# A change to a kernel

A Trainium2 kernel in Tile. Each change is traced through the code before it is run; then its result is given, and at the end why.

## The inputs

From the reference program:

~~~python
D_MODEL = 2048
BATCH = 1
SEQ = 256
DEPTH = 1
PLE_DIM = 256
D_MIX = D_MODEL
MLSTM_HEADS = 4
MLSTM_HEAD_DIM = (D_MIX // 2) // MLSTM_HEADS
MLSTM_WIDTH = MLSTM_HEADS * MLSTM_HEAD_DIM
MLSTM_CHUNK = 64
FOX_HEADS = 8
FOX_HEAD_DIM = (D_MIX - MLSTM_WIDTH) // FOX_HEADS
FOX_WIDTH = FOX_HEADS * FOX_HEAD_DIM
FOX_BLOCK = 128
D_FF = ((8 * D_MODEL // 3 + 255) // 256) * 256
CONV_WIDTH = 3
EPS = 1e-6
IN_SIZES = (MLSTM_WIDTH, MLSTM_WIDTH, MLSTM_WIDTH, MLSTM_WIDTH, MLSTM_HEADS, MLSTM_HEADS,
            FOX_WIDTH, FOX_WIDTH, FOX_WIDTH, FOX_HEADS)
IN_TOTAL = sum(IN_SIZES)
kernel_name = "hymba_style_mlstm_fox_convffn_ple"
_drawn_inputs = setup_inputs
def setup_inputs(seed: int = 0) -> dict:
    key = jax.random.key(seed)
    ks = jax.random.split(key, 20)
    nrm = jax.random.normal
    f32 = jnp.float32
    x = nrm(ks[0], (BATCH, SEQ, D_MODEL), f32)
    p = nrm(ks[1], (DEPTH, BATCH, SEQ, PLE_DIM), f32)
    mix_norm_g = 1.0 + 0.02 * nrm(ks[2], (DEPTH, D_MODEL), f32)
    w_in = nrm(ks[3], (DEPTH, D_MODEL, IN_TOTAL), f32) * D_MODEL ** -0.5
    m_i_bias = 0.1 * nrm(ks[4], (DEPTH, MLSTM_HEADS), f32)
    m_f_bias = jnp.linspace(3.0, 6.0, MLSTM_HEADS, dtype=f32)[None, :] + 0.01 * nrm(ks[5], (DEPTH, MLSTM_HEADS), f32)
    mlstm_gate_bias = jnp.concatenate([m_i_bias, m_f_bias], axis=-1)
    mlstm_out_g = 1.0 + 0.02 * nrm(ks[6], (DEPTH, MLSTM_WIDTH), f32)
    fox_q_g = 1.0 + 0.02 * nrm(ks[7], (DEPTH, FOX_HEAD_DIM), f32)
    fox_k_g = 1.0 + 0.02 * nrm(ks[8], (DEPTH, FOX_HEAD_DIM), f32)
    fox_f_bias = jnp.linspace(1.0, 5.0, FOX_HEADS, dtype=f32)[None, :] + 0.01 * nrm(ks[9], (DEPTH, FOX_HEADS), f32)
    w_out = nrm(ks[10], (DEPTH, D_MIX, D_MODEL), f32) * D_MIX ** -0.5
    ffn_norm_g = 1.0 + 0.02 * nrm(ks[11], (DEPTH, D_MODEL), f32)
    w_up = nrm(ks[12], (DEPTH, D_MODEL, 2 * D_FF), f32) * D_MODEL ** -0.5
    conv_w = nrm(ks[13], (DEPTH, CONV_WIDTH, D_FF), f32) * CONV_WIDTH ** -0.5
    conv_b = 0.02 * nrm(ks[14], (DEPTH, D_FF), f32)
    w_down = nrm(ks[15], (DEPTH, D_FF, D_MODEL), f32) * D_FF ** -0.5
    ple_norm_g = 1.0 + 0.02 * nrm(ks[16], (DEPTH, D_MODEL), f32)
    w_ple_gate = nrm(ks[17], (DEPTH, D_MODEL, D_MODEL), f32) * D_MODEL ** -0.5
    w_ple_proj = nrm(ks[18], (DEPTH, PLE_DIM, D_MODEL), f32) * PLE_DIM ** -0.5
    return {"x": x, "p": p, "mix_norm_g": mix_norm_g, "w_in": w_in,
            "mlstm_gate_bias": mlstm_gate_bias, "mlstm_out_g": mlstm_out_g,
            "fox_q_g": fox_q_g, "fox_k_g": fox_k_g, "fox_f_bias": fox_f_bias,
            "w_out": w_out, "ffn_norm_g": ffn_norm_g, "w_up": w_up, "conv_w": conv_w,
            "conv_b": conv_b, "w_down": w_down, "ple_norm_g": ple_norm_g,
            "w_ple_gate": w_ple_gate, "w_ple_proj": w_ple_proj}
def setup_inputs(seed=0):
    import zlib
    import numpy as np
    out = dict(_drawn_inputs(seed))
    spreads = {}
    factors = {'mlstm_out_g': 7.57,
     'fox_q_g': 8.0,
     'fox_k_g': 8.0,
     'ffn_norm_g': 4.192,
     'conv_b': 5.95,
     'ple_norm_g': 8.0}
    for name, (base, spread) in spreads.items():
        noise = np.random.default_rng([zlib.crc32(name.encode()), seed]).standard_normal(out[name].shape)
        drawn = base * np.exp(spread * noise) if base else spread * noise
        out[name] = __import__('jax').numpy.asarray(drawn.astype(out[name].dtype))
    for name, factor in factors.items():
        out[name] = (out[name] * factor).astype(out[name].dtype)
    return out
~~~

## The kernel

This version passes the check below. Parts that the changes do not touch are left out, as marked.

~~~python
from collections import deque
from contextlib import ExitStack
import concourse.bass as bass
import concourse.tile as tile
from concourse import mybir
from concourse._compat import with_exitstack
from concourse.masks import make_identity
F32 = mybir.dt.float32
F32R = mybir.dt.float32r
AF = mybir.ActivationFunctionType
ALU = mybir.AluOpType
AX = mybir.AxisListType
P = 128
S = 256
NT = S // P
D = 2048
KD = D // P
# ... lines 18 to 20 left out
FF = 5632
KF = FF // P
EPS = 1e-6
BIG = 1e30
C_MQ, C_MK, C_MV, C_MO, C_MI = 0, 1024, 2048, 3072, 4096
FOX_GROUPS = (512, 512, 416, 416, 408, 416, 408)
GATED = 1032
# ... lines 28 to 35 stand in the diff
    ctx: ExitStack,
    tc: tile.TileContext,
    x, p, mix_norm_g, w_in, mlstm_gate_bias, mlstm_out_g, fox_q_g, fox_k_g, fox_f_bias,
    w_out, ffn_norm_g, w_up, conv_w, conv_b, w_down, ple_norm_g, w_ple_gate, w_ple_proj,
    out,
):
    nc = tc.nc
    act, dve, pe, pool = nc.scalar, nc.vector, nc.tensor, nc.gpsimd
    cp = ctx.enter_context(tc.tile_pool(name="const", bufs=1))
    sm = ctx.enter_context(tc.tile_pool(name="small", bufs=1))
    bp = ctx.enter_context(tc.tile_pool(name="big", bufs=1))
    wp = ctx.enter_context(tc.tile_pool(name="w", bufs=3))
    ps = ctx.enter_context(tc.tile_pool(name="ps", bufs=4, space=bass.MemoryType.PSUM))
    def bank(tag, name):
        return ps.tile([P, 512], F32, tag=tag, name=name)
    def f32(ap):
        return ap.bitcast(F32)
# ... lines 53 to 55 left out
    pool.memset(bp.tile([P, PAD], F32, name="pad")[:, 0:1], 0.0)
    xs = bp.tile([P, NT, D], F32, name="xs")
# ... lines 58 to 60 left out
    warm = bank("mm", "warm")
    for _ in range(9):
        pe.matmul(warm[:, :P], ones, ones, start=True, stop=True)
    ident = cp.tile([P, P], F32, name="ident")
    make_identity(nc, ident)
# ... lines 66 to 68 left out
    for lo, n, src in (
        (0, 16, ffn_norm_g), (16, 16, ple_norm_g), (32, 8, mlstm_out_g), (40, 1, fox_q_g), (41, 1, fox_k_g),
    ):
        pool.dma_start(out=vrows[lo : lo + n, :], in_=src[0].rearrange("(k c) -> k c", c=P))
# ... lines 73 to 77 left out
    g_mix = cp.tile([P, 16], F32, name="g_mix")
    g_ffn, g_ple, g_ml = vT[:, 0:16], vT[:, 16:32], vT[:, 32:40]
    g_fq, g_fk = vT[:, 40:41], vT[:, 41:42]
    def gains(dst, rows, n):
        bk = bank("aux", "gT")
        pe.transpose(bk[:, :n], rows, ident[:n, :n])
# ... lines 84 to 112 stand in the diff
        hi, lo = dst[..., 0:256], dst[..., 256:512]
        if scale is None:
            act.copy(hi, src)
            dve.tensor_sub(lo, src, f32(hi))
        else:
            act.activation(hi, src, AF.Copy, scale=scale)
            dve.scalar_tensor_tensor(out=lo, in0=src, scalar=scale, in1=f32(hi),
                                     op0=ALU.mult, op1=ALU.subtract)
    def transpose_x(dst, k0, g):
        for k in (k0, k0 + 1):
            bk = bank("aux", f"xT{k}")
            for t in range(NT):
                pe.transpose(bk[:, t * P : (t + 1) * P], xs[:, t, k * P : (k + 1) * P], ident)
            split_T(dst[:, k, :], bk[:, 0:256], scale=g[:, k : k + 1])
    def sumsq(ssq, c, n):
        for t in range(NT):
            junk = sm.tile([P, 512], F32, tag="junk", name="junk")[:, :n]
            act.activation(junk, xs[:, t, c * n : (c + 1) * n], AF.Square, accum_out=ssq[:, t, c : c + 1])
    def rsqrt_mean(dst, src, n):
        w = src.shape[1]
        v = sm.tile([P, 16], F32, tag="rs_v", name="rs_v", bufs=2)
        dve.tensor_scalar(v[:, :w], src, 1.0 / n, EPS, op0=ALU.mult, op1=ALU.add)
        pool.tensor_tensor(out=dst, in0=v[:, :w], in1=neghalf[:, :w], op=ALU.pow)
    def rstd_of(ssq, name):
        tot = sm.tile([P, NT], F32, name=f"tot_{name}")
        dve.tensor_reduce(out=tot, in_=ssq, axis=AX.X, op=ALU.add)
        r = sm.tile([P, NT], F32, name=f"rstd_{name}")
        rsqrt_mean(r, tot, D)
        return r
    last = {}
    def traced():
        return nc.cur_bb.bb.instructions[-1]
    side = deque()
    turn = [0]
    def pull(n):
        while n > 0 and side:
            turn[0] ^= 1
            job = side[min(turn[0], len(side) - 1)]
            try:
                next(job)
# ... lines 153 to 192 stand in the diff
    def token_group(w, korder, actT, c0, n, finish, tag="mm", prep=None, load=None, slots=10 ** 6):
        st = {}
        blocks = []
        kb = min(BLK // n, 2 * len(korder))
        starts = [(k0, kb) for k0 in korder[:: kb // 2]]
        if load is not None:
            starts = [(0, 1), (1, 1)] + starts[1:]
        for bi, (k0, kb) in enumerate(starts):
            def fn(hi, lo, bi=bi, k0=k0):
                if bi == 0:
                    st["b"] = [bank(tag, f"tg{t}") for t in range(NT)]
                for t in range(NT):
                    o = st["b"][t][:, :n]
                    for i in range(hi.shape[1]):
                        a = actT()[:, (k0 + i) % slots, :]
                        ah, al = a[:, t * P : (t + 1) * P], a[:, 256 + t * P : 256 + (t + 1) * P]
                        first = bi == 0 and i == 0
                        last = bi == len(starts) - 1 and i == hi.shape[1] - 1
                        pe.matmul(o, ah, hi[:, i, :], start=first, stop=False)
                        pe.matmul(o, ah, lo[:, i, :], start=False, stop=False)
# ... lines 213 to 222 stand in the diff
    def new_aT(name):
        aT["cur"] = apool.tile([P, KD, 512], F32R, tag="aT", name=name)
        return aT["cur"]
    all_k = list(range(0, KD, 2))
    with tc.tile_pool(name="mix", bufs=1) as mp:
        catT = mp.tile([P, KD, 512], F32R, name="catT")
        tri = mp.tile([P, P], F32, name="tri")
# ... lines 230 to 232 left out
        mk_q = mp.tile([P, 3 * P], F32, name="mk_q")
        mk_k = mp.tile([P, 3 * P], F32, name="mk_k")
# ... lines 235 to 242 left out
        r1 = {}
        def load_x(k0):
            cols = slice(k0 * P, (k0 + 2) * P)
            nc.sync.dma_start(out=xs[:, :, cols], in_=xv[:, :, cols])
        def rows():
            for _ in range(4):
# ... lines 249 to 251 left out
        def prep_x(k0):
            transpose_x(hT, k0, g_mix)
            if k0 >= 4:
                with tc.issue_after(last["hi"]):
                    sumsq(ssq1, k0 // 2 - 2, 256)
            if k0 == KD - 2:
                sumsq(ssq1, 6, 256)
                sumsq(ssq1, 7, 256)
                r1["t"] = rstd_of(ssq1, "mix")
                side.append(rows())
        def zbuf():
            return mp.tile([P, NT * GATED], F32, tag="zb", name="zb", bufs=3)
        z = {}
        gates = sm.tile([P, NT, 16], F32, name="gates")
        def evac(dst, c0, n, func=AF.Copy):
            def f(t, b):
                act.activation(dst()[:, t, c0 : c0 + n], b[:, :n], func, scale=r1["t"][:, t : t + 1])
            return f
        def get(name):
            def f():
                if name not in z:
                    z[name] = zbuf()[:, 0:2048].rearrange("p (t c) -> p t c", t=NT)
                return z[name]
            return f
        def after(f, *jobs):
            def h(t, b):
                f(t, b)
                if t == NT - 1:
# ... lines 280 to 286 stand in the diff
                                ("fv", 2056, 1024), ("ff", 3080, 8)):
                i, j = max(c0, a0), min(c1, a0 + n)
                if i >= j:
                    continue
                if name == "mi":
                    dst = lambda t: gates[:, t, 0:8]
                elif name == "ff":
                    dst = lambda t: gates[:, t, 8:16]
                else:
                    def dst(t, name=name, i=i - a0, j=j - a0, c=(a0 - 8) // 512 % 2):
                        if name not in z:
# ... lines 298 to 304 stand in the diff
            def f(t, b):
                for i, j, dst in parts:
                    act.activation(dst(t), b[:, i:j], AF.Copy, scale=r1["t"][:, t : t + 1])
            return f
# ... lines 309 to 315 stand in the diff
                        for f in range(4):
                            junk = sm.tile([P, 512], F32, tag="junk", name="junk")[:, :FD]
                            act.activation(junk, zz[:, c, t, f * FD : (f + 1) * FD], AF.Square,
                                           accum_out=ss[:, c, t, f : f + 1])
                        yield
                r = sm.tile([P, NT * FH], F32, name=f"r_{name}")
                rsqrt_mean(r, ss.rearrange("p c t f -> p (c t f)"), FD)
                yield
                for c in range(2):
                    v = zz[:, c].rearrange("p t (f d) -> p (t f) d", f=4)
                    dve.tensor_mul(v, v, r[:, c * 8 : (c + 1) * 8].unsqueeze(2).broadcast_to([P, 8, FD]))
                    yield
                    T = mp.tile([P, 1536], F32, tag="wt", name="fsq")[:, :1024].rearrange(
                        "p (j g r) -> p j g r", j=4, g=8)
                    dve.transpose(T.rearrange("p j g r -> p g j r"), v.rearrange("p g (j r) -> p g j r", j=4))
                    yield
                    yield from squares(v, T)
                    if name == "fq":
                        act.activation(v, v, AF.Copy, scale=g_fqk)
                ready.add(name)
            side.append(gen())
        def squares(dst, T, per=1):
            n = 0
            for i in range(4):
                for j in range(4):
                    nc.sync.dma_start(out=dst[32 * j : 32 * j + 32, :, 32 * i : 32 * i + 32],
                                      in_=T[32 * i : 32 * i + 32, j])
# ... lines 343 to 346 left out
        def gate_math():
            def gen():
# ... lines 349 to 357 left out
                dve.scalar_tensor_tensor(out=t[0], in0=t[3], scalar=-1.0, in1=t[1], op0=ALU.add, op1=ALU.subtract)
# ... lines 359 to 365 left out
                bk = bank("aux", "Fp")
                pe.matmul(bk[:, 0:12], tri, lf[:, 0, :], start=True, stop=True)
                pe.matmul(bk[:, 12:24], tri, lf[:, 1, :], start=True, stop=False)
                pe.matmul(bk[:, 12:24], ones, lf[:, 0, :], start=False, stop=True)
                Fs = sm.tile([P, NT, 12], F32, name="Fs")
                dve.tensor_copy(Fs, bk[:, 0:24].rearrange("p (t c) -> p t c", t=NT))
# ... lines 372 to 375 left out
                bk = bank("aux", "aFp")
                for tt in range(NT):
                    pe.transpose(bk[:12, tt * P : (tt + 1) * P], aF[:, tt, :], ident)
                aFT = mp.tile([12, S], F32, name="aFT")
                dve.tensor_copy(aFT, bk[:12, :S])
# ... lines 381 to 384 left out
                M = mp.tile([4, S], F32, name="M")
# ... lines 386 to 389 left out
                bk = bank("aux", "Mp")
                for tt in range(NT):
                    pe.transpose(bk[:, tt * 4 : (tt + 1) * 4], M[:, tt * P : (tt + 1) * P], ident[:4, :4])
                m = sm.tile([P, NT, 4], F32, name="m")
                dve.tensor_add(m, Fs[:, :, 0:4], bk[:, 0:8].rearrange("p (t c) -> p t c", t=NT))
                em = sm.tile([P, NT, 4], F32, name="em")
                act.activation(em, m, AF.Exp, scale=-1.0)
                g.update(Fs=Fs, aF=aF, rows=rows, em=em)
                yield
            side.append(gen())
        def row_bcast(tag, h, bufs):
            v = mp.tile([P, 2, 384], F32, tag=tag, name=tag, bufs=bufs)
# ... lines 402 to 404 left out
        def fox_heads():
# ... lines 406 to 408 left out
            def first():
                while "em" not in g:
                    yield
                yield
                for h0 in (0, 2, 4):
                    fetch(h0)
                    yield
            side.append(first())
# ... lines 417 to 423 stand in the diff
                for h0 in pairs:
                    while h0 not in bias:
                        yield
                    for _ in range(3):
                        yield
                    L = bias[h0]
                    for e in range(2):
                        h, B = h0 + e, L[:, e]
                        dve.scalar_tensor_tensor(out=B[:, 0:128], in0=B[:, 0:128], scalar=Fs[:, 0, 4 + h : 5 + h],
                                                 in1=mk_q[:, 0:128], op0=ALU.subtract, op1=ALU.add)
                        dve.scalar_tensor_tensor(out=B[:, 128:384], in0=B[:, 128:384], scalar=Fs[:, 1, 4 + h : 5 + h],
                                                 in1=mk_q[:, 128:384], op0=ALU.subtract, op1=ALU.add)
                    yield
                    mn = sm.tile([P, 2, NT], F32, tag="mn", name="mn", bufs=2)
                    for e in range(2):
                        c, f = divmod(h0 + e, 4)
                        hs = slice(f * FD, (f + 1) * FD)
                        sb = bank("aux", "sc")
                        pe.matmul(sb[:, 0:128], zq[:, c, 0, hs], zk[:, c, 0, hs], start=True, stop=True)
                        pe.matmul(sb[:, 128:384], zq[:, c, 1, hs], zk[:, c, :, hs], start=True, stop=True)
                        dve.scalar_tensor_tensor(out=L[:, e], in0=sb[:, 0:384], scalar=-scale, in1=L[:, e],
                                                 op0=ALU.mult, op1=ALU.add)
# ... lines 446 to 448 left out
                    rs = sm.tile([P, 2, NT], F32, tag="rs", name="rs", bufs=2)
                    for e in range(2):
                        for t, sl in ((0, slice(0, 128)), (1, slice(128, 384))):
                            act.activation(L[:, e, sl], L[:, e, sl], AF.Exp, scale=-1.0, bias=mn[:, e, t : t + 1],
                                           accum_out=rs[:, e, t : t + 1])
                    rr = sm.tile([P, 2, NT], F32, tag="rr", name="rr", bufs=2)
                    yield
                    dve.reciprocal(rr, rs)
                    for e in range(2):
                        for t, sl in ((0, slice(0, 128)), (1, slice(128, 384))):
                            dve.tensor_scalar_mul(L[:, e, sl], L[:, e, sl], rr[:, e, t : t + 1])
                    yield
                    for e in range(2):
                        pt = bank("aux", "pt")
                        for c in range(3):
                            pe.transpose(pt[:, c * P : (c + 1) * P], L[:, e, c * P : (c + 1) * P], ident)
                        act.copy(L[:, e], pt[:, 0:384])
                        yield
                    ob = bank("aux", "ob")
                    for e in range(2):
                        h, o = h0 + e, ob[:, e * 256 : (e + 1) * 256]
                        hs = slice(h * FD, (h + 1) * FD)
# ... lines 471 to 480 left out
        def qk_evac(name, grp, done=None):
            def f(t, b):
                key = name, grp
                if t == 0:
                    qkT[key] = mp.tile([P, 4, NT, P], F32, name=f"{name}T{grp}")
                    qkT["sq", key] = mp.tile([P, 1536], F32, tag="wt", name="sq")[:, :1024].rearrange(
                        "p (j f t r) -> p j f t r", j=4, f=4, t=NT)
                T = qkT["sq", key]
                zz = mp.tile([P, 512], F32, tag="qk", name="zz", bufs=2)
                act.activation(zz, b, AF.Copy, scale=r1["t"][:, t : t + 1])
                dve.transpose(T[:, :, :, t].rearrange("p j f r -> p f j r"), zz.rearrange("p (f j c) -> p f j c", f=4, j=4))
                if t == NT - 1:
                    side.appendleft(spread(qkT[key], T, done))
# ... lines 494 to 571 left out
        def mlstm_gate(heads):
            def gen():
                zo, zv = z["mo"], z["mv"]
                for h in heads:
                    while h not in ha:
                        yield
                    bk = bank("aux", "hap")
# ... lines 579 to 590 left out
        def mv_evac(grp):
            def f(t, b):
                if "mv" not in z:
                    z["mv"] = zbuf().rearrange("p (t c) -> p t c", t=NT)
                    ov = z["mv"].rearrange("p t (h c) -> p t h c", h=MH)[:, :, :, 256:257]
                    pool.memset(ov, 1.0)
                dst = z["mv"][:, t, grp * 516 : (grp + 1) * 516].rearrange("p (h c) -> p h c", h=2)
                act.activation(dst[:, :, 0:256], b.rearrange("p (h c) -> p h c", h=2), AF.Copy,
                               scale=r1["t"][:, t : t + 1])
            return f
        blocks = []
        def add(c0, n, finish, **kw):
            blocks.extend(token_group(w_in, all_k, lambda: hT, c0, n, finish, **kw))
        c0 = 0
# ... lines 605 to 616 left out
        for c in range(2):
            f = evac(get("mo"), c * 512, 512, AF.Sigmoid)
            jobs = [lambda c=c: mlstm_gate((2 * c, 2 * c + 1))] + ([lambda: load_conv(mp)] if c == 1 else [])
            add(C_MO + c * 512, 512, after(f, *jobs))
        ssq2 = sm.tile([P, NT, 4], F32, name="ssq2")
        def resid(c, ssq, dst, gain, room, nt):
            st = {}
            def f(t, b):
                xc = xs[:, t, c * 512 : (c + 1) * 512]
                dve.tensor_add(xc, b, xc)
                if c < nt:
                    if t == 0:
                        st["T"], st["Y"] = room()
                    dve.transpose(st["T"][:, :, 4 * t : 4 * t + 4].rearrange("p j f r -> p f j r"),
                                  xc.rearrange("p (f j r) -> p f j r", f=4, j=4))
                if t == NT - 1:
                    if c < nt:
                        side.append(turned(c, st["T"], st["Y"], dst, gain))
                    else:
                        for k0 in (c * 4, c * 4 + 2):
                            transpose_x(dst(), k0, gain)
                    sumsq(ssq, c, 512)
            return f
        def turned(c, T, Y, dst, gain):
            for n in range(16):
                i, j = divmod(n, 4)
                nc.sync.dma_start(out=Y[32 * j : 32 * j + 32, :, 32 * i : 32 * i + 32], in_=T[32 * i : 32 * i + 32, j])
                yield
            for _ in range(4):
                yield
            for f in range(4):
                k = 4 * c + f
                hi, lo = (dst()[:, k, e * 256 : (e + 1) * 256].rearrange("p (t q) -> p t q", t=NT) for e in range(2))
                src = Y.rearrange("p (t f) q -> p t f q", t=NT)[:, :, f]
                act.activation(hi, src, AF.Copy, scale=gain[:, k : k + 1])
                dve.scalar_tensor_tensor(out=lo, in0=src, scalar=gain[:, k : k + 1], in1=f32(hi),
# ... lines 653 to 655 left out
        def zb_room():
            v = mp.tile([P, NT * GATED], F32, tag="zb", name="turn", bufs=3)
            return (v[:, 0:1024].rearrange("p (j g r) -> p j g r", j=4, g=8),
                    v[:, 1024:2048].rearrange("p (g q) -> p g q", g=8))
        kcat = all_k[4:] + all_k[:4]
        x2T = {}
        def get_x2T():
            if "t" not in x2T:
                x2T["t"] = new_aT("x2T")
            return x2T["t"]
# ... lines 666 to 678 stand in the diff
            pool.memset(h, 0.0)
        sq = {}
        def up_evac(q, ag):
            def f(t, b):
                if ag == 0 and t == 0:
                    sq[q] = fp.tile([P, 2, 4, NT, 4, 32], F32, tag="sq", name="sq")
                z = fp.tile([P, 512], F32, tag="z", name="z", bufs=3)
                act.activation(z, b, AF.Copy, scale=rstd2[:, t : t + 1])
                dve.transpose(sq[q][:, ag, :, t].rearrange("p j f r -> p f j r"),
                              z.rearrange("p (f j c) -> p f j c", f=4, j=4))
                if ag == 1 and t == NT - 1:
                    side.append(ffn_job(q))
            return f
        def ffn_job(q):
            T = sq.pop(q)
            Y = fp.tile([P, 2, 4, NT, 4, 32], F32, tag="Y", name="Y")
            for i in range(4):
                for j in range(4):
                    nc.sync.dma_start(out=Y[32 * j : 32 * j + 32, :, i], in_=T[32 * i : 32 * i + 32, :, j])
# ... lines 698 to 701 left out
            a, g = Y[:, 0], Y[:, 1]
            taps = [cT[:, 44 * w + 4 * q : 44 * w + 4 * q + 4] for w in range(4)]
            c = fp.tile([P, 4, NT, 4, 32], F32, tag="c", name="c")
            H = halo[q % 2]
            E = fp.tile([P, 4, NT, 4, 2], F32, tag="E", name="E", bufs=2)
            e1 = fp.tile([P, 8, 4], F32, tag="e1", name="e1", bufs=2)
# ... lines 708 to 714 left out
            pool.tensor_tensor(out=Em[..., 0], in0=Em[..., 0], in1=e1, op=ALU.add)
            am, cm = (v.rearrange("p i t f r -> p (i t) f r") for v in (a, c))
            for f in range(4):
                act.activation(cm[:, :, f], am[:, :, f], AF.Identity, scale=taps[2][:, f : f + 1],
                               bias=taps[3][:, f : f + 1])
                for d in (1, 2):
                    dve.scalar_tensor_tensor(out=cm[:, :, f, d:32], in0=am[:, :, f, 0 : 32 - d],
                                             scalar=taps[2 - d][:, f : f + 1], in1=cm[:, :, f, d:32],
                                             op0=ALU.mult, op1=ALU.add)
# ... lines 724 to 727 left out
            cf = c.rearrange("p i t f r -> p (i t f r)")
            act.activation(cf, cf, AF.Gelu)
            yield
            u = a.rearrange("p i t f r -> p (i t f r)").rearrange("p (f t i r) -> p f t i r", f=4, t=NT, i=4)
            for f in range(4):
                dve.tensor_mul(u[:, f], c[:, :, :, f].rearrange("p i t r -> p t i r"),
                               g[:, :, :, f].rearrange("p i t r -> p t i r"))
            yield
# ... lines 736 to 776 stand in the diff
        def gate_done(c0, n, last):
            def f(t, b):
                if "r" not in r3:
                    r3["r"] = rstd_of(ssq3, "ple")
                sg = fp.tile([P, 512], F32, tag="z", name="sg", bufs=3)[:, :n]
                w = n // 2 if last and t == NT - 1 else n
                for c in range(0, n, w):
                    sc = sg[:, c : c + w]
                    act.activation(sc, b[:, c : c + w], AF.Sigmoid, scale=r3["r"][:, t : t + 1])
                    dve.tensor_mul(sc, sc, pj[t][:, c : c + w])
                    dve.tensor_add(sc, sc, xs[:, t, c0 + c : c0 + c + w])
                    q = act if last and t == NT - 1 and c else nc.sync
# ... lines 789 to 795 stand in the diff
        'fox_f_bias', 'w_out', 'ffn_norm_g', 'w_up', 'conv_w', 'conv_b', 'w_down', 'ple_norm_g',
        'w_ple_gate', 'w_ple_proj']
_OUTS = [((1, 256, 2048), 'float32')]
def kernel(**inputs):
    import numpy as _np
    import concourse.bacc as _bacc
# ... lines 802 to 806 left out
    for name in _INS:
        a = _np.ascontiguousarray(inputs[name])
        arrays[f"in_{name}_dram"] = a
        args.append(nc.dram_tensor(f"in_{name}_dram", a.shape, _mybir.dt.from_np(a.dtype), kind="ExternalInput").ap())
    for i, (shape, dtype) in enumerate(_OUTS):
        dt = _mybir.dt.from_np(_np.dtype(dtype))
        args.append(nc.dram_tensor(f"out_{i}_dram", shape, dt, kind="ExternalOutput").ap())
# ... lines 814 to 818 left out
~~~

## The check

Each version is built for the chip and then run in the instruction-level simulator with its race detector on. The run must end, and the outputs must be finite and agree with the reference within bounds. A version can fail by a data race, a semaphore race, a deadlock, NaN or inf, wrong values, a read of memory that it has not written, or a refusal by the build. The simulator fills memory that was never written with NaN and refuses most reads of bytes that still belong to an earlier tile. Tile gives a tile its slot at its first write; tiles of one tag take their slots in the order in which the code first writes them, while other ready work may be reordered; a deadlock over slots is found when the kernel is built. The race detector takes semaphore waits and drains, with what follows from them, as order. Queue order serves between TensorE's matmuls and transposes, except in the row-tile case below; on another engine it does not order a compute instruction's write after an earlier compute instruction's read, whatever the distance. It also counts as data races, when nothing orders them, two engines on one PSUM bank and 32-partition quadrant, reads included; two matmuls from different row tiles of one tiling mode into one bank and quadrant; and two Pool instructions in which different Q7 cores both read or both write the same 16 partitions, the cores being counted from each operand's start partition. A wait on an engine's compute instruction covers its earlier compute instructions. Most reads of SBUF or PSUM bytes last written under another tensor's name are refused, padding included.

## Change 1, to the kernel above

~~~diff
--- before.py
+++ after.py
@@ -28,8 +28,10 @@
 BLK = 1024
 RAW, PARTS = 4, 4
 AHEAD_SPLIT = 3
-RAW_FFN = 4
+RAW_FFN = 3
+PARTS_FFN = 1
 QF = 24
+SEVEN = ((3, 5, 7), (13, 15, 17))
 PAD = 112
 @with_exitstack
 def layer_kernel(
@@ -84,29 +86,18 @@
         dve.tensor_copy(dst, bk[:, :n])
     gains(g_mix, g1, 16)
     cT = cp.tile([P, 4 * KF], F32, name="cT")
-    pT = bp.tile([P, 2, 512], F32R, name="pT")
     def load_conv(mp):
         def gen():
             cs = mp.tile([P, 512], F32, tag="qk", name="cs", bufs=2)
             act.dma_start(out=cs[0:88, 0:128], in_=conv_w[0, 0:2].rearrange("w (k c) -> (w k) c", c=P))
             act.dma_start(out=cs[0:44, 128:256], in_=conv_w[0, 2].rearrange("(k c) -> k c", c=P))
             act.dma_start(out=cs[44:88, 128:256], in_=conv_b[0].rearrange("(k c) -> k c", c=P))
-            pr = mp.tile([P, 512], F32, tag="qk", name="pr", bufs=2)
-            act.dma_start(out=pr.rearrange("p (t d) -> p t d", t=NT), in_=p[0, 0].rearrange("(t p) d -> p t d", p=P))
             for _ in range(4):
                 yield
             bk = bank("aux", "cTp")
             for i in range(2):
                 pe.transpose(bk[:, i * 88 : (i + 1) * 88], cs[0:88, i * P : (i + 1) * P], ident[:88, :88])
             dve.tensor_copy(cT, bk[:, :176])
-            yield
-            bk = bank("aux", "pTp")
-            for k in range(2):
-                for t in range(NT):
-                    pe.transpose(bk[:, k * 256 + t * P : k * 256 + (t + 1) * P],
-                                 pr[:, t * 256 + k * P : t * 256 + (k + 1) * P], ident)
-            for k in range(2):
-                split_T(pT[:, k, :], bk[:, k * 256 : (k + 1) * 256])
             yield
         side.append(gen())
     def split_T(dst, src, scale=None):
@@ -153,40 +144,64 @@
                 n -= 1
             except StopIteration:
                 side.remove(job)
-    def run_stream(blocks, pulls, ramp=False, more=None):
-        nb = len(blocks)
-        raws, parts = {}, {}
+    class Step:
+        def __init__(self, fn, srcs=(), split=None, frees=(), prep=None, load=None):
+            self.fn, self.srcs, self.split, self.frees = fn, srcs, split, frees
+            self.prep, self.load, self.raws = prep, load, []
+    more_parts = {}
+    def halves(raw, w):
+        extra = more_parts.get("pool")
+        n = more_parts["n"] = more_parts.get("n", -1) + 1
+        src = wp if extra is None or n % (PARTS + PARTS_FFN) < PARTS else extra
+        bufs = PARTS if src is wp else PARTS_FFN
+        hi = src.tile([P, BLK], F32R, tag="hi", name="hi", bufs=bufs)
+        lo = src.tile([P, BLK], F32R, tag="lo", name="lo", bufs=bufs)
+        act.copy(hi[:, :w], raw[:, :w])
+        last["hi"] = traced()
+        dve.tensor_sub(lo[:, :w], raw[:, :w], f32(hi[:, :w]))
+        return hi, lo
+    def run_stream(steps, pulls, ramp=False, more=None):
+        nb = len(steps)
+        ring = RAW + (RAW_FFN if more else 0)
+        loads = [(st, i) for st in steps for i in range(len(st.srcs))]
+        index = {(id(st), i): n for n, (st, i) in enumerate(loads)}
+        freed = [False] * len(loads)
+        parts = {}
+        nl = 0
+        deep = AHEAD_SPLIT
+        if more:
+            more_parts.update(pool=more, n=-1)
+            deep += PARTS_FFN
+        def load():
+            nonlocal nl
+            while nl < len(loads) and (nl < ring or freed[nl - ring]):
+                st, i = loads[nl]
+                if i == 0 and st.load is not None:
+                    st.load()
+                src = st.srcs[i]
+                kb, n = src.shape[1], src.shape[2]
+                if nl % ring < RAW:
+                    raw = wp.tile([P, BLK], F32, tag="raw", name=f"raw{nl}", bufs=RAW)
+                else:
+                    raw = more.tile([P, BLK], F32, tag="raw", name=f"raw{nl}", bufs=RAW_FFN)
+                nc.sync.dma_start(out=raw[:, : kb * n].rearrange("p (k n) -> p k n", k=kb), in_=src)
+                st.raws.append(raw)
+                nl += 1
         split = 0
-        ring = RAW + (RAW_FFN if more else 0)
-        for i in range(-ring, nb):
-            j = i + ring
-            if j < nb:
-                src, _, _, load = blocks[j]
-                if load is not None:
-                    load()
-                kb, n = src.shape[1], src.shape[2]
-                if j % ring < RAW:
-                    raws[j] = wp.tile([P, BLK], F32, tag="raw", name=f"raw{j}", bufs=RAW)
-                else:
-                    raws[j] = more.tile([P, BLK], F32, tag="raw", name=f"raw{j}", bufs=RAW_FFN)
-                nc.sync.dma_start(out=raws[j][:, : kb * n].rearrange("p (k n) -> p k n", k=kb), in_=src)
-            ahead = min(AHEAD_SPLIT, 1 + i // 2) if ramp else AHEAD_SPLIT
-            while i >= -1 and split < min(nb, i + ahead + 1):
-                j, split = split, split + 1
-                src, _, prep, _ = blocks[j]
-                if prep is not None:
-                    prep()
-                kb, n = src.shape[1], src.shape[2]
-                w = kb * n
-                raw = raws.pop(j)
-                hi = wp.tile([P, BLK], F32R, tag="hi", name=f"hi{j}", bufs=PARTS)
-                lo = wp.tile([P, BLK], F32R, tag="lo", name=f"lo{j}", bufs=PARTS)
-                act.copy(hi[:, :w], raw[:, :w])
-                last["hi"] = traced()
-                dve.tensor_sub(lo[:, :w], raw[:, :w], f32(hi[:, :w]))
-                parts[j] = [v[:, :w].rearrange("p (k n) -> p k n", k=kb) for v in (hi, lo)]
+        load()
+        for i in range(-1, nb):
+            ahead = min(deep, 1 + i // 2) if ramp else deep
+            while split < min(nb, i + ahead + 1):
+                st = steps[split]
+                if st.prep is not None:
+                    st.prep()
+                parts[split] = st.split(st.raws)
+                for f in st.frees:
+                    freed[index[id(f[0]), f[1]]] = True
+                split += 1
+                load()
             if i >= 0:
-                blocks[i][1](*parts.pop(i))
+                steps[i].fn(*parts.pop(i))
                 pull(pulls)
     def wsrc(w, k0, kb, c0, n):
         return w[0, k0 * P : (k0 + kb) * P, c0 : c0 + n].rearrange("(k p) n -> p k n", p=P)
@@ -213,10 +228,72 @@
                         pe.matmul(o, al, hi[:, i, :], start=False, stop=last)
                     if bi == len(starts) - 1:
                         finish(t, st["b"][t])
+            def split(raws, kb=kb):
+                return [v[:, : kb * n].rearrange("p (k n) -> p k n", k=kb) for v in halves(raws[0], kb * n)]
             pair = k0 % 2 == 0
-            blocks.append((wsrc(w, k0, kb, c0, n), fn, pair and prep and (lambda k0=k0: prep(k0)) or None,
-                           pair and load and (lambda k0=k0: load(k0)) or None))
+            st_ = Step(fn, [wsrc(w, k0, kb, c0, n)], split, prep=pair and prep and (lambda k0=k0: prep(k0)) or None,
+                       load=pair and load and (lambda k0=k0: load(k0)) or None)
+            st_.frees = [(st_, 0)]
+            blocks.append(st_)
         return blocks
+    def quad_group(src, seq, unit, tags, mid, end):
+        st, steps, todo = {}, [], []
+        opened = {}
+        def add(ops, srcs=(), split=None, frees=(), after=None):
+            step = Step(None, srcs, split, frees)
+            n0 = len(todo)
+            todo.extend(ops)
+            def fn(hi, lo):
+                for n in range(n0, len(todo)):
+                    if n >= n0 + len(ops):
+                        break
+                    bk, key, h = todo[n]
+                    if bk not in st:
+                        st[bk] = bank(tags[bk[0] == "Q"], f"qg{bk}")
+                    ah, al = unit(*key)
+                    cols = slice(h * 512, (h + 1) * 512)
+                    first = all(t[0] != bk for t in todo[:n])
+                    final = all(t[0] != bk for t in todo[n + 1 :])
+                    pe.matmul(st[bk], ah, hi[:, cols], start=first, stop=False)
+                    pe.matmul(st[bk], ah, lo[:, cols], start=False, stop=False)
+                    pe.matmul(st[bk], al, hi[:, cols], start=False, stop=final)
+                    if final and bk[0] == "D":
+                        end(int(bk[1]) - 1, int(bk[2]) - 1, st[bk])
+                if after is not None:
+                    after()
+            step.fn = fn
+            steps.append(step)
+            return step
+        nclose = [sum(kind == "c2" for kind, _ in seq)]
+        def closed():
+            nclose[0] -= 1
+            if nclose[0] == 0:
+                mid(st)
+        for kind, p in seq:
+            if kind == "R":
+                p, i = divmod(p, 2)
+                ops = [(f"D{t + 1}{n + 1}", (p, f"{t + 1}{i + 1}"), n) for t in range(NT) for n in range(2)]
+                step = add(ops, [src(2 * p + i)], lambda raws: halves(raws[0], BLK))
+                step.frees = [(step, 0)]
+            elif kind == "o1":
+                opened[p] = step = add([("D12", (p, "E3"), 1), ("D11", (p, "12"), 0)], [src(2 * p), src(2 * p + 1)],
+                                       lambda raws: halves(raws[1], BLK))
+            elif kind == "o2":
+                def split(_, step=opened[p]):
+                    r0, r1 = step.raws
+                    hl = halves(r0, 512)
+                    for dst, oth in ((r0[:, 0:512], r0[:, 512:1024]), (r0[:, 512:1024], r1[:, 512:1024]),
+                                     (r1[:, 512:1024], r0[:, 0:512]), (r1[:, 0:512], r1[:, 512:1024])):
+                        dve.tensor_add(dst, dst, oth)
+                    return hl
+                add([("Q1", (p, "11"), 0)], split=split)
+            elif kind == "c1":
+                add([("Q5", (p, "E5"), 0), ("Q7", (p, "E7"), 1)],
+                    split=lambda _, step=opened[p]: halves(step.raws[0], BLK), frees=[(opened[p], 0)])
+            else:
+                add([("Q6", (p, "E6"), 1), ("D21", (p, "22"), 0)],
+                    split=lambda _, step=opened[p]: halves(step.raws[1], BLK), frees=[(opened[p], 1)], after=closed)
+        return steps
     dp = ctx.enter_context(tc.tile_pool(name="rows", bufs=1, space=bass.MemoryType.DRAM))
     apool = ctx.enter_context(tc.tile_pool(name="acts", bufs=1))
     aT = {}
@@ -280,7 +357,7 @@
                     for j in jobs:
                         j()
             return h
-        def halves(name):
+        def zhalves(name):
             return z[name][:, 0:2048].rearrange("p (c t d) -> p c t d", c=2, t=NT)
         def fox_part(c0, c1):
             for name, a0, n in (("mi", 0, 8), ("fq", 8, 512), ("fq", 520, 512), ("fk", 1032, 512), ("fk", 1544, 512),
@@ -298,7 +375,7 @@
                             z[name] = zbuf()
                         if name == "fv":
                             return z[name][:, t * 1024 + i : t * 1024 + j]
-                        return halves(name)[:, c, t, i:j]
+                        return zhalves(name)[:, c, t, i:j]
                 yield i - c0, j - c0, dst
         def fox_evac(c0, c1):
             parts = list(fox_part(c0, c1))
@@ -309,7 +386,7 @@
         ready = set()
         def fox_norm(name):
             def gen():
-                zz = halves(name)
+                zz = zhalves(name)
                 ss = sm.tile([P, 2, NT, 4], F32, name=f"ss_{name}")
                 for c in range(2):
                     for t in range(NT):
@@ -417,7 +494,7 @@
             def gen(pairs):
                 while "em" not in g or len(ready) < 2:
                     yield
-                zq, zk = halves("fq"), halves("fk")
+                zq, zk = zhalves("fq"), zhalves("fk")
                 zv = z["fv"][:, 0:2048].rearrange("p (t c) -> p t c", t=NT)
                 scale = FD ** -0.5
                 Fs = g["Fs"]
@@ -666,13 +743,14 @@
         for c in range(4):
             grp = token_group(w_out, kcat, lambda: catT, c * 512, 512, resid(c, ssq2, get_x2T, g_ffn, zb_room, 2))
             if c == 0:
-                src, fn, _, _ = grp[4]
-                grp[4] = (src, lambda hi, lo, fn=fn: (pull(10 ** 6), fn(hi, lo)), None, None)
+                grp[4].fn = lambda hi, lo, fn=grp[4].fn: (pull(10 ** 6), fn(hi, lo))
             blocks.extend(grp)
         run_stream(blocks, 2, ramp=True)
         pull(10 ** 6)
     with tc.tile_pool(name="ffn", bufs=1) as fp:
         uT = fp.tile([P, QF, 512], F32R, name="uT")
+        uE = fp.tile([P, max(map(len, SEVEN)), 3, 256], F32R, name="uE")
+        in_seven = {p: i for ps_ in SEVEN for i, p in enumerate(ps_)}
         rstd2 = rstd_of(ssq2, "ffn")
         halo = [fp.tile([P, 4, NT, 4, 2], F32, name=f"halo{i}") for i in range(2)]
         for h in halo:
@@ -736,41 +814,121 @@
             k = 4 * q % QF
             split_T(uT[:, k : k + 4, :], u.rearrange("p f t i r -> p f (t i r)"))
             yield
-        def sq_room():
-            T = fp.tile([P, 2, 4, NT, 4, 32], F32, tag="sq", name="turnT")
-            Y = fp.tile([P, 2, 4, NT, 4, 32], F32, tag="Y", name="turnY")
-            return (T[:, 0].rearrange("p j t f r -> p j (t f) r"),
-                    Y[:, 0].rearrange("p i t f r -> p (i t f r)").rearrange("p (g q) -> p g q", g=8))
+            for p in (2 * q, 2 * q + 1):
+                if p in in_seven:
+                    f = 2 * (p % 2)
+                    v = u[:, f : f + 2].rearrange("p f t i r -> p f t (i r)")
+                    e = cf[:, 0:512].rearrange("p (e s) -> p e s", e=4)
+                    a11, a12, a21, a22 = v[:, 0, 0], v[:, 1, 0], v[:, 0, 1], v[:, 1, 1]
+                    for dst, p0, p1 in ((e[:, 1], a21, a22), (e[:, 3], a21, a11), (e[:, 2], a11, e[:, 1]),
+                                        (e[:, 0], a12, e[:, 2])):
+                        dve.tensor_sub(dst, p0, p1)
+                    yield
+                    first = uT[:, 2 * p % QF].rearrange("p (e t s) -> p e t s", e=2, t=NT)[:, :, 1]
+                    rest = uE[:, in_seven[p]].rearrange("p u (e s) -> p u e s", e=2)
+                    for hi, lo, w in ((first[:, 0], first[:, 1], e[:, 0]), (rest[:, :, 0], rest[:, :, 1], e[:, 1:4])):
+                        act.copy(hi, w)
+                        dve.tensor_sub(lo, w, f32(hi))
+                    yield
+        def sq_rooms():
+            st = {}
+            def room(n):
+                if "T" not in st:
+                    st["T"] = fp.tile([P, 2, 4, NT, 4, 32], F32, tag="sq", name="turnT")
+                    st["Y"] = fp.tile([P, 2, 4, NT, 4, 32], F32, tag="Y", name="turnY")
+                return (st["T"][:, n].rearrange("p j t f r -> p j (t f) r"),
+                        st["Y"][:, n].rearrange("p i t f r -> p (i t f r)").rearrange("p (g q) -> p g q", g=8))
+            return room
         ssq3 = sm.tile([P, NT, 4], F32, name="ssq3")
         x3T = {}
         def get_x3T():
             if "t" not in x3T:
                 x3T["t"] = new_aT("x3T")
             return x3T["t"]
-        def part_sum(c):
-            def f(t, b):
-                xc = xs[:, t, c * 512 : (c + 1) * 512]
-                dve.tensor_add(xc, b, xc)
-            return f
         blocks = []
         x2 = aT["cur"]
         def up(q):
             for ag in range(2):
                 blocks.extend(token_group(w_up, all_k, lambda: x2, ag * FF + q * 512, 512, up_evac(q, ag),
                                           tag=("mm", "aux")[ag]))
-        def down(k0, k1, finish):
-            for c in range(4):
-                grp = token_group(w_down, list(range(k0, k1, 2)), lambda: uT, c * 512, 512, finish(c), slots=QF)
+        def u_unit(p, name):
+            if name in ("E5", "E6", "E7"):
+                v = uE[:, in_seven[p], "567".index(name[1])]
+                return v[:, 0:128], v[:, 128:256]
+            t, i = (1, 0) if name == "E3" else (int(name[0]) - 1, int(name[1]) - 1)
+            v = uT[:, (2 * p + i) % QF]
+            return v[:, t * P : (t + 1) * P], v[:, 256 + t * P : 256 + (t + 1) * P]
+        def weave(rs, ss):
+            r = [("R", 2 * p + i) for p in rs for i in range(2)]
+            s = [(kind, p) for p in ss for kind in ("o1", "o2", "c1", "c2")]
+            head, tail = r[:2], r[-4:]
+            r = r[2:-4]
+            seq = []
+            for i, x in enumerate(s):
+                seq.append(x)
+                while len(r) * len(s) > (len(s) - 1 - i) * (len(r) + sum(y[0] == "R" for y in seq)):
+                    seq.append(r.pop(0))
+            return head + seq + r + tail
+        def tmp(i):
+            return fp.tile([P, 512], F32, tag="z", name=f"t{i}", bufs=3)
+        pT = {}
+        def load_p():
+            pr = tmp(3).rearrange("p (t d) -> p t d", t=NT)
+            nc.sync.dma_start(out=pr, in_=p[0, 0].rearrange("(t p) d -> p t d", p=P))
+            for _ in range(6):
+                yield
+            bk = bank("aux", "pTp")
+            for k in range(2):
+                for t in range(NT):
+                    pe.transpose(bk[:, k * 256 + t * P : k * 256 + (t + 1) * P], pr[:, t, k * P : (k + 1) * P], ident)
+            pT["t"] = fp.tile([P, 2, 512], F32R, tag="c", name="pT")
+            for k in range(2):
+                split_T(pT["t"][:, k, :], bk[:, k * 256 : (k + 1) * 256])
+            yield
+        def down_mid(c, ends):
+            def f(st):
+                if ends and c == 2:
+                    side.append(load_p())
+                xc = [[xs[:, t, (c + n) * 512 : (c + n + 1) * 512] for n in range(2)] for t in range(NT)]
+                a, b = tmp(0), tmp(1)
+                act.copy(a, st["Q1"])
+                dve.tensor_add(xc[0][0], st["Q1"], xc[0][0])
+                dve.tensor_sub(b, st["Q6"], a)
+                dve.tensor_add(a, st["Q5"], b)
+                dve.tensor_add(b, st["Q7"], b)
+                dve.tensor_add(xc[0][1], xc[0][1], a)
+                dve.tensor_add(a, st["Q7"], a)
+                dve.tensor_sub(xc[1][0], xc[1][0], b)
+                dve.tensor_add(xc[1][1], xc[1][1], a)
+            return f
+        def down_end(c, ends):
+            room = sq_rooms()
+            done = [resid(c + n, ssq3, get_x3T, g_ple, lambda n=n: room(n), 3) for n in range(2)] if ends else None
+            def f(t, n, b):
+                if ends:
+                    done[n](t, b)
+                else:
+                    xc = xs[:, t, (c + n) * 512 : (c + n + 1) * 512]
+                    dve.tensor_add(xc, b, xc)
+            return f
+        def down(pairs, seven, ends):
+            seq = weave([p for p in pairs if p not in seven], seven)
+            first = [i for i, (kind, p) in enumerate(seq) if kind == "R" and p // 4 == pairs[-1] // 2][0]
+            for c in (0, 2):
+                cols = w_down[0][:, c * 512 : (c + 2) * 512].rearrange("k (h n) -> k h n", h=2)
+                tags = ("aux", "mm") if (c == 0) == ends else ("mm", "aux")
+                grp = quad_group(lambda k, cols=cols: cols[k * P : (k + 1) * P], seq, u_unit, tags, down_mid(c, ends),
+                                 down_end(c, ends))
                 if c == 0:
-                    src, fn, _, _ = grp[-2]
-                    grp[-2] = (src, lambda hi, lo, fn=fn: (pull(10 ** 6), fn(hi, lo)), None, None)
+                    st = grp[first]
+                    st.fn = lambda hi, lo, fn=st.fn: (pull(10 ** 6), fn(hi, lo))
                 blocks.extend(grp)
         for q in range(6):
             up(q)
-        down(0, 20, part_sum)
+        down(range(0, 10), SEVEN[0], False)
         for q in range(6, KF // 4):
             up(q)
-        down(20, KF, lambda c: resid(c, ssq3, get_x3T, g_ple, sq_room, 3))
+        down(range(10, 22), SEVEN[1], True)
         r3, pj = {}, {}
         def proj_done(t, b):
             pj[t] = b
@@ -789,7 +947,7 @@
                     q.dma_start(out=out[0, t * P : (t + 1) * P, c0 + c : c0 + c + w], in_=sc)
             return f
         for c0, n in ((0, 512), (512, 512), (1024, 512), (1536, 256), (1792, 256)):
-            blocks.extend(token_group(w_ple_proj, [0], lambda: pT, c0, n, proj_done, tag="aux"))
+            blocks.extend(token_group(w_ple_proj, [0], lambda: pT["t"], c0, n, proj_done, tag="aux"))
             blocks.extend(token_group(w_ple_gate, all_k, get_x3T, c0, n, gate_done(c0, n, c0 == 1792)))
         run_stream(blocks, 2, more=fp)
 _INS = ['x', 'p', 'mix_norm_g', 'w_in', 'mlstm_gate_bias', 'mlstm_out_g', 'fox_q_g', 'fox_k_g',
~~~

### Trace

1. Hunks in order.
- Constants: `RAW_FFN` 4→3, new `PARTS_FFN = 1`, new `SEVEN`.
- `pT` leaves `bp`, and `load_conv` loses its p part.
- `run_stream` is rewritten around `Step`, `halves` and a `freed` list. Tag `raw` becomes 4 in `wp` plus 3 in `fp`; tags `hi`/`lo` become 4 in `wp` plus 1 in `fp`.
- `token_group` emits `Step`s. New `quad_group` uses four D banks and four Q banks, on tags `mm` and `aux`.
- The old `halves(name)` becomes `zhalves` at its visible uses.
- New tile `uE`; `ffn_job` gains difference operands; `sq_room` becomes `sq_rooms`.
- `load_p` builds `pT` in tag `c`. `down` runs column pairs c = 0, 2 and finishes through `resid(..., 3)`.
- The projection reads `pT["t"]`.

2. Algebra of the seven products. In `ffn_job`: e1 = a21−a22, e3 = a21−a11, e2 = a11−a21+a22, e0 = a12−a11+a21−a22. e0 goes to the t=1 half of slot `2 * p % QF`, which `u_unit` reads as "E3". `rest` holds E5 = e1, E6 = e2, E7 = e3. The weight adds give r0 = (B11+B12, B12+B22) and r1 = (B11+B12+B21+B22, B11+B12+B22).
- C12: Q5+Q6−Q1+D12 = A11B12+(A11−A21+A22)B22+E3·B22 = A11B12+A12B22.
- C21: D21−(Q7+Q6−Q1) = A22B21+A21B11.
- C22: Q7+Q5+Q6−Q1 = A21B12+A22B22.
- C11: Q1+D11.

`down_mid` forms exactly these. The overwritten a21 is read by no other unit, since "11", "12" and "22" are the only plain units of a seven pair. The values are right.

3. Raw ring. Can a step split before its raw is loaded? With `more`, load n needs `freed[n - 7]`. First half: pair 3's r0 and r1 are loads 2 and 3, R2 is load 4, R3 is load 5. c1 frees load 2 before load 9 is needed, and c2 frees load 3 before load 10. In the second half one R follows every S step, so from r0 to c1 come r1 and two R loads, still under 7. In the first stream the ring is 4 and each token step frees its own load at its split. Every step finds its raws.

4. hi/lo slots. `deep` is 4 in the second stream, so parts i to i+4 are alive at `fn(i)`. That is five pairs, against 4 in `wp` plus 1 in `fp`, with `n % 5 < 4` choosing the pool. Each step calls `halves` once, so part m reuses m−5, whose matmuls are already traced. o2 fills only 512 columns and Q1 reads only `h = 0`. This closes.

5. PSUM. First half: c=0 has D on `mm` and Q on `aux`; c=2 swaps them. Second half: c=0 has D on `aux` and Q on `mm`; c=2 has D on `mm` and Q on `aux`. Each tag has four banks. Q is evacuated in `mid` after the last c2, D at the last R step. The next group's D therefore takes banks whose evacuations are already traced. `load_p` takes an `aux` bank only after Q has been evacuated. No cycle appears.

6. uT and uE order. First-half sequence: R0 R1, then twelve S steps with R2, R3, R4, R5, R8, R9, R12, R13 between them, then R16..R19. The flush sits at the first R with `p // 4 == 4`, which is R16. Pair 7 needs job q=3, appended 32 up-steps before `down`, so 64 pulls are shared with q=4. Part of `ffn_job` is left out, but what is printed is consistent with it being finished. uE is reused by q=6 only after the first half is traced.

7. Is `pT["t"]` set before the projection? The second-half sequence for c=2 is 30 steps: two head R, (S,R)×12, four tail R. The last c2 is step 24, where `mid` appends `load_p`. Before that, `turned` for c=0 and c=1 got 2 pulls at their append and 48 in steps 0..23. Each takes 20 printed yields, plus whatever stands in the left-out lines 653 to 655; one yield per f would make 24, or 48 for both. `load_p` needs seven nexts and gets 12 pulls through step 29. With at most one yield per f, it is in place by step 30.

8. x3T: are all sixteen k columns written before the gate matmuls read them? `down_end(2, True)` builds `resid(2, ..., 3)` and `resid(3, ..., 3)`. For column 2, `if c < nt` with nt=3 takes `side.append(turned(c, st["T"], st["Y"], dst, gain))`. Column 3 runs `transpose_x` at once. All four D banks close at the last R unit, k=43, step 29, so column 2's job joins `side` only there. Before the change, column 3's own twelve steps followed column 2 and gave that job 24 further pulls.

9. Counting from step 29. `blocks` continues with one projection step (`[0]`, kb=2) and then the gate group, k0 = 0, 2, 4, 6, 8, ... Each step is followed by `pull(2)`:
- after step 29: 2
- after step 30 (projection): 4
- after steps 31 to 34 (gate k0 = 0, 2, 4, 6): 6, 8, 10, 12

Step 35 is gate k0=8. `turned` yields once for each of 16 DMAs and then four more times, so it needs 20 yields before its first `act.activation(hi, src, AF.Copy, ...)`. At twelve nexts it has issued twelve of its sixteen DMAs, and x3T columns 8..11 have no writer traced.

10. Does anything flush before step 35? `pull(10 ** 6)` appears in `down` only for `if c == 0`, at the first R of q=10. `gate_done` and `proj_done` do not pull, and these gate steps have no `prep`. Other jobs in `side` would only slow `turned`. `get_x3T` returns the tile in any case, so no Python error hides the gap. Dependencies follow code order: the matmul's read of `x3T[:, 8, :]` precedes its write in the trace, so no wait on that write can exist; the later write waits for the read instead. Step 36 (k=10, 14 pulls) reads columns 10 and 11 in the same state.

11. What do those bytes hold? x3T takes the single `aT` slot of `apool`, last written as x2T (and held before that by whatever else used the tag). Columns 8..11 were last written under the name x2T. The read is of another tile's data, which is refused, rather than finite wrong values.

12. Remaining places. `uE` adds 9 KiB and the `fp` hi/lo pair 8 KiB, while one raw and `pT` in `bp` give back 8 KiB. The total cannot be formed from the printed lines. The new DVE adds and subtracts read SBUF operands starting at partition 0, with at most one PSUM input each.

13. Weighing. The algebra, rings, banks and `pT` hold. The early read of x3T columns 8..11 depends only on trace order and so occurs on every schedule. It comes from keeping nt=3 although columns 2 and 3 now end in the same step. The forecast is a refused read of an earlier tile's bytes in the first gate group; an overflow of SBUF is a lesser possibility.

Verdict before the run: it reads memory that it has not written, or goes out of bounds (chance of passing: 4 in 100).

### Result

The version read memory that it had not written, or went out of bounds.

~~~text
RuntimeError: Attempt to read data for sbuf tensor x3T_9484 (id: 1579) accessed memory that's potentially conflicting with
  - x2T_3609 (line 301, id: 606)
~~~

## Trying a fix

Steps 8 to 11 found this fault. The refused read is of `x3T_9484` (id 1579); the conflicting earlier tile is `x2T_3609` (id 606, line 301). Column 2 must leave the deferred `turned` path: `transpose_x` in `resid` writes columns 8..11 before the gate reads.

~~~diff
--- before.py
+++ after.py
@@ -904,5 +904,5 @@
         def down_end(c, ends):
             room = sq_rooms()
-            done = [resid(c + n, ssq3, get_x3T, g_ple, lambda n=n: room(n), 3) for n in range(2)] if ends else None
+            done = [resid(c + n, ssq3, get_x3T, g_ple, lambda n=n: room(n), 2) for n in range(2)] if ends else None
             def f(t, n, b):
                 if ends:
~~~

Columns 2 and 3 are now transposed directly in step 29, on `aux` banks that `down_mid` emptied at step 24, while D holds `mm`. Columns 0 and 1 have more than 60 pulls before the gate group, enough for about 48 yields beside `load_p`. No tag is added. The remaining risk is a second fault in the seven-product path, a race or a wrong value, that the early refusal hid. Chance of passing: 86 in 100.

The patched version passed the check.

The run confirms the cause and the cure; it was not made on a chip. The patch orders nothing extra. It gives up column 2's deferred turn by DMA: eight more TensorE transposes now stand in step 29, beside column 3's eight. The forecast's "must" is too strict: a `pull(10 ** 6)` before the gate step with k0=8 would also put the writes ahead of the reads (not run). The forecast's "about 48 yields" is a guess at lines 653 to 655, left out, which the forecast does not say; the pass does not settle that count. No other printed place needs the same mend.

## Why change 1 failed

The deciding rule is that a read traced before its write gets no wait on it; it follows from the code's order and Tile's tracking. Before the change, column 3's twelve steps gave column 2's job 24 more nexts, 36 in all before the gate step with k0=8, so `nt` 3 was safe. A chip would multiply by x2T's values and gate wrongly (not run); the harm is real.

The trace in hindsight. Steps 8 to 11 decided it, and they hold. The result settles the doubt over the name in the slot. The refusal came in the simulator, after the build, so the failing run already shows that the tiles of step 12 fit and that `pT["t"]` was set before step 30 read it, as step 7 expected. It does not give the number of yields in `turned`. Step 6 rested on a left-out part of `ffn_job`, and step 7 on left-out lines of `turned`.

To carry over. When a change makes two column groups finish in one step, recount how many pulls a deferred writer still gets before the first reader of its tile is traced, against the yields it needs.
